# A change to a kernel

A Trainium2 kernel in Tile. Each change is traced through the code before it is run; then its result is given, and at the end why.

## The inputs

From the reference program:

~~~python
D_MODEL = 1024
BATCH = 1
SEQ = 256
DEPTH = 1
GRID_W = 64
CTX_LEN = 256
NA_HEADS = 8
NA_HEAD_DIM = 64
NA_WIDTH = NA_HEADS * NA_HEAD_DIM
WIN_H = 8
WIN_W = 16
NA_KEY_COLS = 2 * WIN_W
ML_HEADS = 4
ML_QK_DIM = 64
ML_V_DIM = 128
ML_QK_WIDTH = ML_HEADS * ML_QK_DIM
ML_WIDTH = ML_HEADS * ML_V_DIM
ML_CHUNK = 64
GATE_SOFTCAP = 15.0
ROPE_BASE = 10000.0
N_EXPERTS = 32
TOP_K = 4
D_EXPERT = D_MODEL
SWIGLU_ALPHA = 1.702
SWIGLU_LIMIT = 7.0
EXPERT_BLOCK = 128
NORM_EPS = 1e-6
NEG_INF = -1e30
CTX_SPLITS = (NA_WIDTH, NA_WIDTH, ML_QK_WIDTH, ML_WIDTH, 4 * ML_HEADS)
LAT_SPLITS = (NA_WIDTH, ML_QK_WIDTH, ML_WIDTH, D_MODEL, D_MODEL)
IN_SPLITS = CTX_SPLITS + LAT_SPLITS
N_CTX_COLS = 2 * NA_WIDTH + ML_QK_WIDTH + ML_WIDTH + 4 * ML_HEADS
N_IN_COLS = N_CTX_COLS + NA_WIDTH + ML_QK_WIDTH + ML_WIDTH + 2 * D_MODEL
DEPTH_2 = 2
CONV_DIM = 512
CONV_WIDTH = 3
RET_HEADS = 4
RET_HEAD_DIM = 128
RET_DIM = RET_HEADS * RET_HEAD_DIM
GLA_HEADS = 4
GLA_KEY_HEAD_DIM = 64
def setup_inputs(seed=0):
    out = dict(first_inputs(seed))
    for name, value in second_inputs(seed + 1).items():
        if name != "x":
            out[name + "_2"] = value
    return out
def setup_inputs(seed=0):
    import zlib
    import numpy as np
    out = dict(_drawn_inputs(seed))
    spreads = {}
    factors = {'g_ffn_post': 3.817, 'b_gate': 8.0, 'b_lin': 8.0, 'b_down': 8.0, 'gla_b_a_2': 3.249}
    for name, (base, spread) in spreads.items():
        noise = np.random.default_rng([zlib.crc32(name.encode()), seed]).standard_normal(out[name].shape)
        drawn = base * np.exp(spread * noise) if base else spread * noise
        out[name] = __import__('jax').numpy.asarray(drawn.astype(out[name].dtype))
    for name, factor in factors.items():
        out[name] = (out[name] * factor).astype(out[name].dtype)
    return out
~~~

## The kernel

This version passes the check below. Parts that the changes do not touch are left out, as marked.

~~~python
from contextlib import ExitStack
import numpy as np
import concourse.bass as bass
import concourse.tile as tile
from concourse import mybir
F32 = mybir.dt.float32
F32R = mybir.dt.float32r
BF16 = mybir.dt.bfloat16
I32 = mybir.dt.int32
U8 = mybir.dt.uint8
AF = mybir.ActivationFunctionType
ALU = mybir.AluOpType
AX = mybir.AxisListType
PSUM = bass.MemoryType.PSUM
P = 128
T = 256
D = 1024
# ... lines 18 to 20 left out
class Weights:
    def __init__(self, k, ahead):
        self.k, self.ahead = k, ahead
        self.items = []
        self.out = {}
        self.loaded = 0
        self.released = 0
        self.tiles = {}
        self.halves = []
        self.nsplit = 0
# ... lines 31 to 36 stand in the diff
        self.items.append((ap, split, pool or "raw"))
        if split:
            kk = ap.shape[1]
            for h in range(2):
                self.halves.append((i, h * kk // 2, kk // 2))
    def load(self):
        k = self.k
        while self.loaded < len(self.items) and not self.paused:
# ... lines 45 to 48 left out
            a, b = ap.shape[1], int(np.prod(ap.shape[2:]))
# ... lines 50 to 68 left out
    def borrow(self):
# ... lines 70 to 74 left out
        self.lent.append(t)
# ... lines 76 to 79 left out
    def split(self, upto, after=()):
        k, nc = self.k, self.k.nc
        n_new = 0
        while self.nsplit <= min(upto, len(self.halves) - 1):
            i, k0, kk = self.halves[self.nsplit]
            if i != self.released:
                break
            raw = self.take()
            n = raw.shape[2]
            hi = k.hl.tile([P, kk, n], F32R, tag="hi", name="hi")
            lo = k.hl.tile([P, kk, n], F32R, tag="lo", name="lo")
            with ExitStack() as order:
                for ins in after[min(len(after) - 1, n_new)] if after else ():
                    order.enter_context(k.tc.issue_after(ins))
                nc.scalar.activation(hi, raw[:, k0:k0 + kk, :], AF.Copy)
                nc.vector.tensor_tensor(lo, raw[:, k0:k0 + kk, :], hi.bitcast(F32), op=ALU.subtract)
            self.made[self.nsplit] = (hi, lo, kk, n)
            if k0 > 0:
                self.release()
            self.nsplit += 1
            n_new += 1
    def half(self):
        self.split(self.nused + self.ahead)
        r = self.made.pop(self.nused)
# ... lines 104 to 110 stand in the diff
class Kit:
    def __init__(self, ctx, tc, d, raw_bufs=4, ahead=2):
        self.ctx, self.tc, self.nc, self.d = ctx, tc, tc.nc, d
        self.const = ctx.enter_context(tc.tile_pool(name="const", bufs=1))
        self.psa = ctx.enter_context(tc.tile_pool(name="psa", bufs=2, space=PSUM))
        self.psb = ctx.enter_context(tc.tile_pool(name="psb", bufs=4, space=PSUM))
        self.pools = {"raw": (ctx.enter_context(tc.tile_pool(name="raw", bufs=raw_bufs)), raw_bufs)}
        self.small = ctx.enter_context(tc.tile_pool(name="small", bufs=4))
        self.hl = None
        self.w = Weights(self, ahead)
# ... lines 121 to 124 left out
    def pb(self, name="pb"):
        return self.psb.tile([P, 512], F32, tag="b", name=name)
    def mm(self, out, l, r, start, stop, skip=False):
        return self.nc.tensor.matmul(out, l, r, start=start, stop=stop, skip_group_check=skip)
# ... lines 129 to 142 left out
    def tok_half(self, ps, xh, xl, k0, half, tbs=(0, 1), first=False, last=False):
        hi, lo, kk, n = half
        for j in range(kk):
            for tb in tbs:
                s = slice(tb * P, tb * P + P)
# ... lines 148 to 151 left out
                for o, out in enumerate(outs):
                    c = slice(o * w, o * w + w)
                    self.mm(out, h, hi[:, j, c], f, False)
                    self.mm(out, h, lo[:, j, c], False, False)
                for o, out in enumerate(outs):
                    c = slice(o * w, o * w + w)
                    self.mm(out, l, hi[:, j, c], False, e)
    def feat_half(self, ps, xh, xl, k0, half, first=False, last=False):
        hi, lo, kk, n = half
        for j in range(kk):
            h, l = xh[:, k0 + j, :], xl[:, k0 + j, :]
            for c in range(n // P):
                s = slice(c * P, c * P + P)
                f, e = first and j == 0 and c == 0, last and j == kk - 1
                self.mm(ps[:, c, :], hi[:, j, s], h, f, False, skip=True)
                self.mm(ps[:, c, :], hi[:, j, s], l, False, False, skip=True)
                self.mm(ps[:, c, :], lo[:, j, s], h, False, e, skip=True)
    def tok_unit(self, xh, xl, nh=4):
        ps = self.pa("t")
# ... lines 171 to 179 left out
    def feat_unit(self, xh, xl, bank):
        ps = bank.rearrange("p (c t) -> p c t", c=2)
# ... lines 182 to 189 left out
    def rstd(self, ssq, n, cols=1):
        nc = self.nc
        ms = self.small.tile([P, cols], F32, tag="ms", name="ms")
        nc.vector.tensor_scalar(ms, ssq, 1.0 / n, EPS, op0=ALU.mult, op1=ALU.add)
        r = self.small.tile([P, cols], F32, tag="rs", name="rs")
        nc.gpsimd.tensor_tensor(r, ms, self.mhalf.to_broadcast([P, cols]), op=ALU.pow)
        return r
    def junk(self):
        return self.sc2.tile([P, 512], F32, tag="junk", name="junk", bufs=1)
# ... lines 199 to 207 left out
    def rms_rows(self, xs, junk):
        ssq = self.small.tile([P, 1], F32, tag="ssq", name="ssq")
        self.nc.scalar.activation(junk, xs, AF.Square, accum_out=ssq)
        return self.rstd(ssq, D)
    def split_to(self, hi, lo, src):
        a = self.nc.scalar.activation(hi, src, AF.Copy)
        b = self.nc.vector.tensor_tensor(lo, src, hi.bitcast(F32), op=ALU.subtract)
        return [a.ins, b.ins]
    def transpose4(self, name, src):
        pt = self.pb(name)
# ... lines 218 to 220 left out
def tables():
    f = np.float32
    i = np.arange(P)
    ident = np.eye(P, dtype=f)
    t = np.arange(T)
    tri = (t[None, :] >= i[:, None]).astype(f)
    dk = 128
    log_g = np.log(1.0 - 2.0 ** (-5.0 - np.arange(4)))
    diff = t[None, :] - i[:, None]
    decay = np.where(diff[None] >= 0, np.exp(log_g[:, None, None] * np.maximum(diff, 0)[None]), 0.0) * dk ** -0.5
    decay = np.ascontiguousarray(decay.transpose(1, 0, 2)).astype(f)
    half = 64
    freq = np.power(f(10000.0), -np.arange(half, dtype=f) / f(half)).astype(f)
# ... lines 234 to 240 stand in the diff
    ang = np.stack([(tok // 64).astype(f)[:, None] * inv, (tok % 64).astype(f)[:, None] * inv], 1)
    cos1 = np.repeat(np.cos(ang)[:, :, None, :], 2, 2)
    sin1 = np.stack([-np.sin(ang), np.sin(ang)], 2)
    rope = np.concatenate([cos1.reshape(2, P, 64), sin1.reshape(2, P, 64)], 0).astype(f)
    qc = 63 - i % 64
    kc = np.arange(64)
    cs = np.clip(qc - 8, 0, 48)
    window = np.where((kc[None] >= cs[:, None]) & (kc[None] < cs[:, None] + 16), 0.0, -1e30).astype(f)
    le = i[:, None] <= i[None, :]
    causal = np.where(np.stack([le, le.T], 1), 0.0, -1e30).astype(f)
# ... lines 251 to 257 stand in the diff
    it = c.tile([P, P + 2], F32, name="ident")
    nc.sync.dma_start(it, d["c_ident"])
    k.ident, k.sel = it[:, 0:P], it[:, P:P + 2]
    k.mhalf = c.tile([P, 1], F32, name="mhalf")
    nc.vector.memset(k.mhalf, -0.5)
    nc.scalar.activation(c.tile([P, 1], F32, name="warm"), k.mhalf, AF.Sigmoid)
def load_rest(k):
    nc, d, c = k.nc, k.d, k.const
    k.tri = c.tile([P, T], F32, name="tri")
    nc.sync.dma_start(k.tri, d["c_tri"])
    e = k.m1.tile([P, 576], F32, name="early")
    nc.sync.dma_start(e, d["c_early"])
    k.cos1 = e[:, 0:128].rearrange("p (b n) -> p b n", b=2)
    k.sin1 = e[:, 128:256].rearrange("p (b f a i) -> p b f a i", b=2, f=2, a=2)
    k.window = e[:, 256:320]
# ... lines 273 to 293 stand in the diff
NEG = -1e30
def weights1(d):
    ada = d["w_ada"][0]
    w_in = d["w_in"][0]
    def cond(i):
        if i < 4:
# ... lines 300 to 321 left out
def block1(k, x, ctx_in, free, ready):
    nc, d, m1, m1e = k.nc, k.d, k.m1, k.m1e
    st = {}
    bg = lambda g: (k.bg.append(g), g)[1]
    v = m1.tile([P, 100], F32, name="v1cols")
    off = {}
    def vectors(names, r0):
# ... lines 329 to 336 left out
        def finish():
            pt = k.pb("vT")
# ... lines 339 to 342 left out
    nc.sync.dma_start(ctx_in, d["ctx"][0].rearrange("(b p) d -> p b d", p=P))
# ... lines 344 to 346 left out
    nc.sync.dma_start(k.bgt, d["b_mlstm_gates"].rearrange("o k h -> o (k h)").to_broadcast([P, 16]))
# ... lines 348 to 355 left out
    for name, src in (("x", x), ("c", ctx_in)):
        xT = m1e.tile([P, 8, T], F32, tag="na_k" if name == "x" else "na_v", name="xnT")
        for tb in range(2):
            junk = k.scr.tile([P, D], F32, tag="s4", name="junk")
            rs = k.rms_rows(src[:, tb, :], junk)
            xn = k.scr.tile([P, D], F32, tag="s4", name="xn")
# ... lines 362 to 373 left out
    def cond(i):
        pm = k.pb("ada")
        for u in range(2):
            w = k.w.take()
            for j in range(4):
                k.mm(pm[32 * j:32 * j + 32, :], sc[:, 4 * u + j, :], w[:, j, :], u == 0, u == 1)
# ... lines 380 to 383 left out
        pt = k.pb("mT")
        for c in range(4):
            k.mm(pt[:, n * c:n * c + n], ms[:, c * P:c * P + P], k.sel[:, 0:n], True, True)
        if i < 4:
            b = b_ada[:, 0:16].rearrange("p (w c) -> p w c", w=2)[:, :, 2 * i:2 * i + 2].unsqueeze(3).to_broadcast([P, 2, 2, 2])
# ... lines 389 to 394 left out
    def modulate(q):
        sA = k.small.tile([P, 2, 2], F32, tag="sA", name="sA")
        g = col("g_mix_pre")[:, 2 * q:2 * q + 2].unsqueeze(2).to_broadcast([P, 2, 2])
        nc.vector.scalar_tensor_tensor(sA, mod[:, 1, 2 * q:2 * q + 2, :], 1.0, g, op0=ALU.add, op1=ALU.mult)
        for name, (hi, lo), w in (("x", hx, 0), ("c", hc, 1)):
# ... lines 400 to 407 left out
            s = (slice(None), slice(2 * q, 2 * q + 2))
# ... lines 409 to 431 left out
        ps = k.pa("u")
# ... lines 433 to 446 left out
        for tb in range(2):
# ... lines 448 to 537 left out
    ps = unit2(512)
# ... lines 539 to 546 left out
    ps = unit2(256)
# ... lines 548 to 551 left out
    def mlstm():
# ... lines 553 to 602 left out
        for tb in range(2):
            sq = k.sc2.tile([P, 4, P], F32, tag="s2", name="sq")
# ... lines 605 to 614 left out
        for tb in range(2):
# ... lines 616 to 628 left out
        ps = k.feat_unit(hx[0], hx[1], pt[:, i, :])
# ... lines 630 to 632 left out
    for i in range(2):
        pt = k.pa("ak")
        k.mid = lambda: cond(7 + i)
        for j in range(2):
            half = k.w.half()
            k.middle(j == 0)
            for b, (hi, lo) in enumerate((hx, hc)):
# ... lines 640 to 651 left out
    def na_bias(c):
        bt = m1e.tile([P, 2, 6, 64], F32, tag="bias", name="bias", bufs=2)
        src = d["rpb"]
        for par in range(2):
            for h in range(2):
                base = (2 * c + h) * 465 + (4 + par) * 31 + 15 - 63
                ap = bass.AP(src.tensor, src.offset + base, [[1, 64], [31, 6], [1, 64]])
                nc.sync.dma_start(bt[64 * par:64 * par + 64, h], ap)
        b2 = bt.rearrange("p h r c -> p (h r) c")
        nc.gpsimd.tensor_tensor(b2, b2, k.window.unsqueeze(1).to_broadcast([P, 12, 64]), op=ALU.add)
        return bt
    def attention():
        bt = na_bias(0)
        for c in range(4):
            pT = [m1e.tile([P, 4, T], F32, tag="w4", name="pT", bufs=2) for _ in range(2)]
            nb = None
            for qt in range(2):
                t = slice(qt * P, qt * P + P)
                ps = [k.pb("as"), k.pb("as")]
                for par in range(2):
                    q = slice(64 * par, 64 * par + 64)
                    k.mm(ps[par], aq[q, c, t], ak[q, c, :], True, True)
                pr = []
                for par in range(2):
                    loc = ps[par][:, 0:T].rearrange("p (r c) -> p r c", r=4)
                    nc.vector.tensor_tensor(loc, loc, bt[:, par, 2 - 2 * qt:6 - 2 * qt, :], op=ALU.add)
                    mx = k.small.tile([P, 1], F32, tag="mx", name="mx")
                    nc.vector.tensor_reduce(mx, ps[par], axis=AX.X, op=ALU.max, negate=True)
                    p = m1e.tile([P, 512], F32, tag="r2", name="p", bufs=4)
                    den = k.small.tile([P, 1], F32, tag="pd", name="pd")
                    nc.scalar.activation(p, ps[par], AF.Exp, bias=mx, accum_out=den)
                    nc.vector.reciprocal(den, den)
                    nc.vector.tensor_scalar(p, p, den, None, op0=ALU.mult)
                    pr.append(p)
                yield
                for par in range(2):
                    pt = k.transpose4("pT", pr[par])
                    if par:
                        nc.vector.tensor_copy(pT[par][:, :, t][:, :, ::-1], pt)
                    else:
                        nc.scalar.copy(pT[par][:, :, t][:, :, ::-1], pt)
# ... lines 693 to 695 left out
            po = k.pb("ao")
            for b in range(4):
                for par in range(2):
                    k.mm(po[64 * par:64 * par + 64, 0:T], av[:, b, (2 * c + par) * 64:(2 * c + par) * 64 + 64], pT[par][:, b, :], b == 0, b == 3)
# ... lines 700 to 703 left out
    merged = m1.tile([P, 2, D], F32, tag="v1", name="merged")
    om = st["om"]
    for h in range(2):
        k.mid = lambda: cond(10 + h)
        ps = unit2(512)
        sg = m1.tile([P, 2, 512], F32, tag="so", name="sg")
        nc.scalar.activation(sg, ps, AF.Sigmoid)
        ps = k.tok_unit(om[0], om[1], 2)
        nc.vector.tensor_tensor(merged[:, :, h * 512:h * 512 + 512], sg, ps, op=ALU.mult)
    sgs = []
    for h in range(2):
        ps = unit2(512)
        sg = m1.tile([P, 2, 512], F32, tag="hm" if h else "ml_kT", name="sga")
        nc.scalar.activation(sg, ps, AF.Sigmoid)
        sgs.append(sg)
# ... lines 719 to 723 left out
    def m_T(h):
        for tb in range(2):
            pt = k.transpose4("mTp", merged[:, tb, 512 * h:512 * h + 512])
            s = (slice(None), slice(4 * h, 4 * h + 4), slice(tb * P, tb * P + P))
            k.split_to(mT[0][s], mT[1][s], pt)
            yield
    def gain(n, c0, dst, dg):
        gv = k.small.tile([P, 8], F32, tag="gv", name="gv")
        nc.vector.tensor_tensor(gv, mod2[:, c0:c0 + 8], col(n), op=ALU.mult)
        nc.vector.tensor_tensor(dg, k.ident.unsqueeze(1).to_broadcast([P, 8, P]), gv.unsqueeze(2).to_broadcast([P, 8, P]), op=ALU.mult)
        def product():
            for h in range(2):
                ps = k.pb("gain")
                k.mm(ps, k.tri[:, P:T], dg[:, 4 * h:4 * h + 4, :].rearrange("p a b -> p (a b)"), True, True)
# ... lines 738 to 740 left out
    gain("g_mix_post", 0, gm, k.scr.tile([P, 8, P], F32, tag="s4", name="dg"))()
    one = k.small.tile([P, 1], F32, tag="one", name="one")
    nc.scalar.activation(one, gm[:, 0:1], AF.Exp, scale=0.0)
    for h in range(2):
        ps = k.tok_unit(oT[0], oT[1], 2)
        nc.vector.tensor_tensor(sgs[h], sgs[h], ps, op=ALU.mult)
        mh = merged[:, :, h * 512:h * 512 + 512]
# ... lines 748 to 750 left out
    gain_f = gain("g_ffn_post", 24, k.gf, m1.tile([P, 8, P], F32, tag="ml_kT", name="dgf"))
# ... lines 752 to 763 left out
    for tb in range(2):
# ... lines 765 to 767 left out
        if tb:
            ins = ready(0)
            with k.tc.issue_after(ins):
                gain_f()
        norms(k, accs[tb], gm, x[:, tb, :])
    ready(1)
def norms(k, ps, gain, xs, tb=0, g=None, pair=None):
    nc = k.nc
# ... lines 776 to 784 stand in the diff
        nc.vector.scalar_tensor_tensor(xs[:, c], u[:, c], rs, xs[:, c], op0=ALU.mult, op1=ALU.add)
        if pair:
            sq = nc.scalar.activation(k.junk(), xs[:, c], AF.Square, accum_out=s[:, h:h + 1])
    if not pair:
        return
    rs = k.rstd2(s)
    xg = []
    for c in cols:
        t = k.sc2.tile([P, 512], F32, tag="s2", name="xg")
        ins = nc.vector.scalar_tensor_tensor(t, xs[:, c], rs, g[:, c], op0=ALU.mult, op1=ALU.mult)
        xg.append(t)
    chain = [ins.ins, sq.ins]
    def transposes():
        for h in range(2):
            q = (slice(None), slice(4 * h, 4 * h + 4), slice(tb * P, tb * P + P))
# ... lines 800 to 802 left out
NE = 32
CAP = 64
def weights_moe(d):
    def blocks(w):
        return [w[2 * i * P:2 * i * P + 2 * P, :].rearrange("(k p) n -> p k n", p=P) for i in range(4)]
    wg, wl, wd = d["w_gate"][0], d["w_lin"][0], d["w_down"][0]
    out = []
    for e in range(NE):
        out += blocks(wg[e]) + blocks(wl[e])
        if e:
            out += blocks(wd[e - 1])
    return out + blocks(wd[NE - 1])
# ... lines 815 to 821 left out
def setup_moe(k, mc):
# ... lines 823 to 826 left out
    nc.sync.dma_start(br, d["b_router"][0:1, :].to_broadcast([P, NE]))
# ... lines 828 to 830 left out
    nc.vector.tensor_tensor(k.wr, wr, k.fA.unsqueeze(2).to_broadcast([P, 8, NE]), op=ALU.mult)
    pl = k.pb("cB")
    for c in range(8):
        k.mm(pl[:, 0:NE], k.fB[:, c:c + 1].to_broadcast([P, P]), wr[:, c, :], c == 0, c == 7)
# ... lines 835 to 837 left out
    nc.vector.tensor_copy(k.bsel, k.bself)
    out = []
    for n in ("b_gate", "b_lin"):
        b = k.scr.tile([96, D], F32, tag="s4", name="b3")
# ... lines 842 to 851 left out
        out.append(b3)
    k.bg_, k.bl_ = out
class Router:
# ... lines 855 to 863 left out
        self.sums = {}
    def transposed(self, tb, xs, xT):
        k, nc = self.k, self.k.nc
        s = k.small.tile([P, 2], F32, tag="ssq2", name="ssq2")
        for q in range(2):
            h = slice(512 * q, 512 * q + 512)
            pt = k.transpose4("hT", xs[:, h])
            nc.vector.tensor_copy(xT[:, 4 * q:4 * q + 4, :], pt)
            nc.scalar.activation(k.junk(), xs[:, h], AF.Square, accum_out=s[:, q:q + 1])
        pl = k.pb("lg")
        for c in range(8):
            ins = k.mm(pl[:, 0:NE], xT[:, c, :], k.wr[:, c, :], c == 0, c == 7)
        self.sums[tb] = s, pl
        return ins.ins
# ... lines 878 to 890 left out
        for tb in range(2):
# ... lines 892 to 900 left out
    def places(self):
        k, nc = self.k, self.k.nc
        mask = self.mask
        pr = k.pb("rk")
        ones = k.tri[:, P:T]
        k.mm(pr[:, 0:32], k.tri[:, 0:P], mask[:, 0, :], True, True)
        k.mm(pr[:, 32:64], ones, mask[:, 0, :], True, False)
        k.mm(pr[:, 32:64], k.tri[:, 0:P], mask[:, 1, :], False, True)
        nc.vector.tensor_tensor(self.rank, mask, pr[:, 0:64].rearrange("p (b e) -> p b e", b=2), op=ALU.mult)
    def counts(self):
        k, nc = self.k, self.k.nc
        pr = k.pb("cnt")
        ones = k.tri[:, P:T]
        for tb in range(2):
            k.mm(pr[:, 0:32], ones, self.mask[:, tb, :], tb == 0, tb == 1)
# ... lines 916 to 929 left out
def moe(k, me, x, ro, sg, sb, between, pauses):
# ... lines 931 to 934 left out
        for tb in range(2):
# ... lines 936 to 941 left out
    def onehots(g):
        oh = me.tile([P, 2, 4, CAP], F32, tag="oh", name="oh", bufs=2)
        ow = k.scr.tile([P, 2, 4, 2, CAP], F32, tag="s4", name="ow")
        xg = me.tile([P, 8, 4 * CAP], F32, tag="xg", name="xg", bufs=2)
        step = gather(k, xg, x, oh.rearrange("p b e s -> p b (e s)"), sg, sb, 4 * CAP)
        def places(lo, hi):
            sh = [P, 2, hi - lo, CAP]
# ... lines 949 to 969 left out
        ps = k.pb(name)
# ... lines 971 to 990 left out
        ps = product(lambda c: aT[:, c % 4, c // 4, :], "dn", pause=pause)
# ... lines 992 to 995 left out
        for tb in range(2):
# ... lines 997 to 1003 left out
    def ahead(q):
# ... lines 1005 to 1096 left out
        for tb in range(2):
# ... lines 1098 to 1105 left out
        for tb in range(2):
# ... lines 1107 to 1131 left out
        ps = product("w_down", lambda c: aT[:, c % 4, c // 4, :])
        nc.scalar.activation(tb_, ps, AF.Copy)
        for tb in range(2):
# ... lines 1135 to 1140 left out
for _n, _s in (("cu", 512), ("cb", 512), ("cc", 512), ("rq", 512), ("rk", 512), ("rv", 512), ("rg", 512),
               ("gq", 256), ("gk", 256), ("gv", 512), ("gr", 512), ("ga", 16),
# ... lines 1143 to 1145 left out
def weights2(d, l):
# ... lines 1147 to 1158 left out
    out += feat_in("gq") + feat_in("gk") + tok_in("gv")
# ... lines 1160 to 1169 left out
    for i in range(nf):
        out += [feat(g, i * 256), feat(u, i * 256)]
        if i:
            out.append(down[i - 1])
    out.append(down[nf - 1])
    return out
def setup2(k, me):
# ... lines 1177 to 1181 left out
    for l in range(2):
# ... lines 1183 to 1190 left out
        k.off2.append(off)
    pt = k.pb("rowsT")
# ... lines 1193 to 1195 left out
    tmp = k.scr.tile([P, 4, 2, 64], F32, tag="s4", name="angles")
# ... lines 1197 to 1200 left out
    ang = tmp[:, 0]
    for b in range(2):
        nc.vector.tensor_scalar(ang[:, b, :], k.freq2, pos[:, b:b + 1], None, op0=ALU.mult)
    k.cos2 = c.tile([P, 2, 64], F32, name="cos2")
    k.sin2 = c.tile([P, 2, 2, 64], F32, name="sin2")
    two_pi = 2.0 * np.pi
    c1 = 6.28125
    c2 = float((np.float32(two_pi - c1).view(np.uint32) & np.uint32(0xFFFFF000)).view(np.float32))
    c3 = float(np.float32(two_pi - c1 - c2))
    lim = float(np.float32(3.1415925))
    for shift, out in ((0.0, k.sin2[:, :, 1, :]), (0.25, k.cos2)):
        n_i = k.sc2.tile([P, 2, 64], I32, tag="s2", name="n_i")
        nc.vector.tensor_scalar(n_i, ang, 1.0 / two_pi, shift, op0=ALU.mult, op1=ALU.add)
        n_f = tmp[:, 1]
        nc.vector.tensor_copy(n_f, n_i)
        rr = tmp[:, 2]
# ... lines 1217 to 1219 left out
        if shift:
            nc.vector.tensor_scalar(rr, rr, np.pi / 2, None, op0=ALU.add)
# ... lines 1222 to 1226 left out
def layer2(k, l, x, hT, last):
    nc, d, mx = k.nc, k.d, k.mx
    off, cols = k.off2[l], k.cols2
    (hh, hl), chain, tr = hT
    st = {}
    wga = mx.tile([P, 8, 32], F32, tag="wga", name="wga")
    nc.gpsimd.memset(wga, 0.0)
    wa2 = mx.tile([P, 256], F32, tag="wa2", name="wa2")
# ... lines 1235 to 1238 left out
    ba = mx.tile([P, 256], F32, tag="ba", name="ba")
    nc.sync.dma_start(ba, d["gla_b_a_2"][l:l + 1, :].to_broadcast([P, 256]))
    npost = mx.tile([P, D], F32, tag="npost", name="npost")
    nc.sync.dma_start(npost, d["norm_mix_post_2"][l:l + 1, :].to_broadcast([P, D]))
    gpre = mx.tile([P, D], F32, tag="gpre", name="gpre")
    nc.sync.dma_start(gpre, d["norm_ffn_pre_2"][l:l + 1, :].to_broadcast([P, D]))
    def rotate(ps, name):
        for tb in range(2):
            qs = mx.tile([P, 4, 2, 64], F32, tag="q2d", name="qs", bufs=2)
            nc.scalar.activation(qs, ps[:, tb, :].rearrange("p (h a f) -> p h a f", h=4, a=2), AF.Copy)
            ro = mx.tile([P, 4, 2, 64], F32, tag="q2e", name="ro", bufs=2)
            for a in range(2):
                nc.gpsimd.tensor_tensor(ro[:, :, a, :], qs[:, :, 1 - a, :],
                                        k.sin2[:, tb, a, :].unsqueeze(1).to_broadcast([P, 4, 64]), op=ALU.mult)
            q8 = qs.rearrange("p h a f -> p (h a) f")
            nc.vector.tensor_tensor(q8, q8, k.cos2[:, tb, :].unsqueeze(1).to_broadcast([P, 8, 64]), op=ALU.mult)
            nc.vector.tensor_tensor(qs, qs, ro, op=ALU.add)
            st[name, tb] = qs
    def heads_T(name, dst, tag):
        t = mx.tile([P, 4, T], F32, tag=tag, name=dst)
        yield
        for tb in range(2):
# ... lines 1261 to 1264 left out
    def copy_tok(ps, tag):
        t = mx.tile([P, 2, 512], F32, tag=tag, name=tag)
        nc.scalar.activation(t, ps, AF.Copy)
        return t
    def pv(S, v, name):
        py = [k.pb(name), k.pb(name)]
        for h in range(4):
            o = slice(h * P, h * P + P)
            s00, s01, s11 = S(h)
            k.mm(py[0][:, o], s00, v[:, 0, o], True, True)
            k.mm(py[1][:, o], s01, v[:, 0, o], True, False)
            k.mm(py[1][:, o], s11, v[:, 1, o], False, True)
        return py
# ... lines 1278 to 1288 stand in the diff
            if h % 2:
                yield
        py = pv(lambda h: (S[h][:, 0:P], S[h][:, P:T], S[h][:, T:T + P]), rv, "ry")
        for tb in range(2):
            y = mx.tile([P, 512], F32, tag="y", name="yr", bufs=2)
            p4 = py[tb].rearrange("p (h v) -> p h v", h=4)
# ... lines 1295 to 1298 left out
            nc.vector.tensor_tensor(y.rearrange("p (h v) -> p h v", h=4), p4, m2.unsqueeze(2).to_broadcast([P, 4, P]), op=ALU.subtract)
            st["yb", tb] = y
        yield
    def gla_gate():
        pg = k.pb("ga")
        n = 0
        for i in range(2):
            for src in (hh, hl):
                for j in range(4):
# ... lines 1308 to 1326 stand in the diff
        pg = k.pb("GT")
        for c in range(2):
            o = 256 * c
            k.mm(pg[:, o:o + 256], la[:, 0, c * P:c * P + P], k.tri, True, False)
            k.mm(pg[:, o + P:o + 256], la[:, 1, c * P:c * P + P], k.tri[:, 0:P], False, True)
        GT = mx.tile([P, 2, T], F32, tag="GT", name="GT")
# ... lines 1333 to 1335 left out
    def gla_chain():
        gq, gk, gv, GT = st["gq"], st["gk"], st["gv"], st["GT"]
        S = mx.tile([P, 2, 4, P], F32, tag="q4a", name="gS")
        So = mx.tile([P, 2, 2, P], F32, tag="q2o", name="gSo")
        def z_level(n):
# ... lines 1341 to 1344 left out
            df = mx.tile([P, 2, T], F32, tag="q2d", name="df", bufs=2)
            d4 = v(df)
            nc.gpsimd.tensor_tensor(d4, g4, g4[:, :, m - 1:m].to_broadcast([P, 2 * T // n, n]), op=ALU.subtract)
            nc.scalar.activation(d4[:, :, 0:m], d4[:, :, 0:m], AF.Exp, scale=-1.0 / 16.0)
            nc.scalar.activation(d4[:, :, m:n], d4[:, :, m:n], AF.Exp, scale=1.0 / 16.0)
            z = mx.tile([P, 2, T], F32, tag="q2e", name="zl", bufs=2)
            z4 = v(z)
# ... lines 1352 to 1370 stand in the diff
        for i, n in enumerate(LEVELS):
            zn = z_level(LEVELS[i + 1]) if i + 1 < len(LEVELS) else None
            if n == T:
                ps = [k.pb("go"), k.pb("go")]
                for c in range(2):
                    for par in range(2):
                        q = slice(64 * par, 64 * par + 64)
                        k.mm(ps[par][:, c * P:c * P + P], z[q, c, 0:P], z[q, c, P:T], True, True)
# ... lines 1379 to 1388 stand in the diff
            yield
        py = pv(lambda h: (S[:, h % 2, h // 2 * 2, :], So[:, h % 2, h // 2, :], S[:, h % 2, h // 2 * 2 + 1, :]), gv, "gy")
        for tb in range(2):
            y = mx.tile([P, 512], F32, tag="y", name="yg", bufs=2)
            nc.scalar.activation(y, py[tb], AF.Copy)
            st["yc", tb] = y
        yield
    def finish(name, sz, gcol, pair):
        yh, yl = pair
        for tb in range(2):
            y = st[name, tb]
            y4 = y.rearrange("p (h v) -> p h v", h=4)
            sq = k.sc2.tile([P, 4, P], F32, tag="s2", name="sq")
            nc.scalar.activation(sq, y4, AF.Square)
            s2 = k.small.tile([P, 4], F32, tag="hs", name="hs")
            nc.vector.tensor_reduce(s2, sq, axis=AX.X, op=ALU.add)
            rs = k.rstd(s2, P, 4)
            nc.vector.tensor_tensor(y4, y4, rs.unsqueeze(2).to_broadcast([P, 4, P]), op=ALU.mult)
# ... lines 1407 to 1409 left out
        for tb in range(2):
            pt = k.transpose4("yT", st.pop((name, tb)))
            yT = k.sc2.tile([P, 4, P], F32, tag="s2", name="yT")
            nc.vector.tensor_tensor(yT, pt, gcol.unsqueeze(2).to_broadcast([P, 4, P]), op=ALU.mult)
            s = (slice(None), slice(None), slice(tb * P, tb * P + P))
# ... lines 1415 to 1417 left out
    def y_pair():
        return (mx.tile([P, 4, T], F32R, tag="yh", name="yh"), mx.tile([P, 4, T], F32R, tag="yl", name="yl"))
    def bg(g):
        k.bg.append(g)
        return g
    hv = k.w.hold(4, chain)
    ps = k.pa("t")
    for tb in range(2):
        if tb:
            tr()
        for i in range(4):
            k.tok_half({tb: [ps[:, tb, :]]}, hh, hl, 2 * i, hv[i], tbs=(tb,), first=i == 0, last=i == 3)
    rotate(ps, "rq")
    g = bg(heads_T("rq", "qT", "q4a"))
    ps = k.tok_unit(hh, hl)
# ... lines 1433 to 1435 left out
    ps = k.tok_unit(hh, hl)
# ... lines 1437 to 1439 left out
    zc = mx.tile([P, 4, T + 2], F32, tag="sg", name="zc")
    nc.gpsimd.memset(zc[:, :, 0:2], 0.0)
    for step in range(3):
        pt = k.pa("cv")
        if step == 2:
            ya = y_pair()
        for i in range(2):
            ps = k.feat_unit(hh, hl, pt[:, i, :])
            z2 = zc[:, 2 * i:2 * i + 2, 2:]
            if step == 0:
                nc.scalar.activation(z2, ps, AF.Copy)
            elif step == 1:
                nc.vector.tensor_tensor(z2, z2, ps, op=ALU.mult)
            else:
# ... lines 1454 to 1460 stand in the diff
                    nc.vector.tensor_tensor(cv, cv, ps[:, c, :], op=ALU.mult)
                    k.split_to(ya[0][:, j, :], ya[1][:, j, :], cv)
    k.drain(g_ret)
    g = bg(gla_gate())
    gqk = mx.tile([P, 2, 2, T], F32, tag="q4b", name="gqk")
    pt = k.pa("gqk")
    nc.scalar.activation(gqk[:, 0], k.feat_unit(hh, hl, pt[:, 0, :]), AF.Copy, scale=0.125)
    nc.scalar.activation(gqk[:, 1], k.feat_unit(hh, hl, pt[:, 1, :]), AF.Copy)
    st["gq"], st["gk"] = gqk[:, 0], gqk[:, 1]
    ps = k.tok_unit(hh, hl)
# ... lines 1471 to 1473 left out
    merged = mx.tile([P, 2, D], F32, tag="merged", name="merged")
    def gated(pair, first=False, wait=None, between=None):
        yh, yl = pair
        for h in range(2):
            ps = k.tok_unit(hh, hl)
            sg = mx.tile([P, 2, 512], F32, tag="sg", name="sg")
# ... lines 1480 to 1483 left out
            m = merged[:, :, h * 512:h * 512 + 512]
# ... lines 1485 to 1491 left out
    def silu_unit():
        ps = k.tok_unit(hh, hl)
        sz = mx.tile([P, 2, 512], F32, tag="sz", name="sz")
        nc.scalar.activation(sz, ps, AF.Sigmoid)
        nc.vector.tensor_tensor(sz, sz, ps, op=ALU.mult)
# ... lines 1497 to 1501 left out
    g = bg(finish("yb", sz, cols[:, o:o + 4], yb))
    gated(yb, wait=g)
# ... lines 1504 to 1507 left out
    g = bg(finish("yc", sz, cols[:, o:o + 4], yc))
    mT = x_pair(k, "mT")
    def m_T(h):
        for tb in range(2):
            pt = k.transpose4("mTp", merged[:, tb, 512 * h:512 * h + 512])
            s = (slice(None), slice(4 * h, 4 * h + 4), slice(tb * P, tb * P + P))
            k.split_to(mT[0][s], mT[1][s], pt)
            yield
    gated(yc, wait=g, between=lambda: bg(m_T(0)))
# ... lines 1517 to 1527 left out
    for tb in range(2):
# ... lines 1529 to 1532 left out
        if tb == 0:
            chain = tr()
    fpost = mx.tile([P, D], F32, tag="npost", name="fpost")
    nc.sync.dma_start(fpost, d["norm_ffn_post_2"][l:l + 1, :].to_broadcast([P, D]))
    if last is None:
        nc.sync.dma_start(gpre, d["norm_mix_pre_2"][l + 1:l + 2, :].to_broadcast([P, D]))
    nf = d["w_ffn_gate_2"].shape[2] // 256
# ... lines 1540 to 1546 stand in the diff
        nc.vector.tensor_tensor(fs, fs, pg, op=ALU.mult)
        nc.vector.tensor_tensor(fs, fs, pu, op=ALU.mult)
        return fs
    prev = a_pair()
    hv = k.w.hold(4, chain)
    fss = []
    for tb in range(2):
        if tb:
            tr()
        ps = k.pb("fgu")
# ... lines 1557 to 1559 left out
        fss.append(swiglu([P, 256], ps[:, 0:256], ps[:, 256:512]))
    def first_T(pair):
        for tb in range(2):
            yield
            pt = k.pb("fT")
            for j in range(2):
                nc.tensor.transpose(pt[:, j * P:j * P + P], fss[tb][:, j * P:j * P + P], k.ident)
            q = (slice(None), slice(None), slice(tb * P, tb * P + P))
# ... lines 1568 to 1573 left out
    for i in range(1, nf):
        pg = k.feat_unit(xp[0], xp[1], k.pb("fg"))
        pu = k.feat_unit(xp[0], xp[1], k.pb("fu"))
# ... lines 1577 to 1585 left out
    for tb in range(2):
        for j, pr in enumerate((prev, pair)):
# ... lines 1588 to 1596 left out
def program(tc, d, out):
    nc = tc.nc
    with ExitStack() as ctx:
        k = Kit(ctx, tc, d, raw_bufs=RAW["raw"], ahead=1)
        for ap, split in weights1(d):
            k.w.add(ap, split=split)
        turn = [n for n in RAW for _ in range(RAW[n])]
        for i, ap in enumerate(weights_moe(d)):
            k.w.add(ap, split=False, pool=turn[i % len(turn)])
# ... lines 1606 to 1612 left out
        k.scr = ctx.enter_context(tc.tile_pool(name="scr", bufs=2))
        k.sc2 = ctx.enter_context(tc.tile_pool(name="sc2", bufs=3))
        load_early(k)
        for tb in range(2):
            nc.sync.dma_start(x[:, tb, :], d["x"][0, tb * P:tb * P + P, :])
        def pool(stack, name, bufs=1, **kw):
            return stack.enter_context(tc.tile_pool(name=name, bufs=bufs, **kw))
        mo, mo2 = ExitStack(), ExitStack()
        with ExitStack() as c1:
            k.xt = pool(c1, "xt1", 2)
            k.hl = pool(c1, "hl1", 3)
# ... lines 1624 to 1628 left out
            def free():
                early.close()
                k.c2 = pool(ctx, "c2", side="right", reuse_waits="tile")
                k.mc = pool(mo, "mc", side="right", reuse_waits="tile")
                k.pools["raw2"] = (pool(mo, "raw2", RAW["raw2"], side="right", reuse_waits="tile"), RAW["raw2"])
# ... lines 1634 to 1646 left out
        me = pool(mo2, "me", reuse_waits="tile")
        k.pools["raw3"] = (pool(mo2, "raw3", RAW["raw3"], reuse_waits="tile"), RAW["raw3"])
        k.w.load()
        def setup(acc):
            ro.counts()
            load3(k, k.scr)
# ... lines 1653 to 1661 stand in the diff
            if tb == 0:
                chain = tr()
        mo.close()
        k.mx = pool(ctx, "mx", reuse_waits="tile")
        def last(tb):
            nc.sync.dma_start(out[0, tb * P:tb * P + P, :], x[:, tb, :])
# ... lines 1668 to 1670 left out
_INS = ['x', 'c', 'ctx', 'c_ctx', 'w_ada', 'b_ada', 'g_mix_pre', 'g_mix_post', 'g_ffn_pre', 'g_ffn_post', 'w_in',
# ... lines 1672 to 1676 left out
def kernel(**inputs):
# ... lines 1678 to 1681 left out
    given = {n: np.ascontiguousarray(inputs[n]) for n in _INS}
    given.update(tables())
    for n, a in given.items():
        arrays[f"in_{n}_dram"] = a
        views[n] = nc.dram_tensor(f"in_{n}_dram", a.shape, mybir.dt.from_np(a.dtype), kind="ExternalInput").ap()
# ... lines 1687 to 1691 left out
~~~

## The check

Each version is built for the chip and then run in the instruction-level simulator with its race detector on. The run must end, and the outputs must be finite and agree with the reference within bounds. A version can fail by a data race, a semaphore race, a deadlock, NaN or inf, wrong values, a read of memory that it has not written, or a refusal by the build. The simulator fills memory that was never written with NaN and refuses most reads of bytes that still belong to an earlier tile. Tile gives a tile its slot at its first write; tiles of one tag take their slots in the order in which the code first writes them, while other ready work may be reordered; a deadlock over slots is found when the kernel is built. The race detector takes semaphore waits and drains, with what follows from them, as order. Queue order serves between TensorE's matmuls and transposes, except in the row-tile case below; on another engine it does not order a compute instruction's write after an earlier compute instruction's read, whatever the distance. It also counts as data races, when nothing orders them, two engines on one PSUM bank and 32-partition quadrant, reads included; two matmuls from different row tiles of one tiling mode into one bank and quadrant; and two Pool instructions in which different Q7 cores both read or both write the same 16 partitions, the cores being counted from each operand's start partition. A wait on an engine's compute instruction covers its earlier compute instructions. Most reads of SBUF or PSUM bytes last written under another tensor's name are refused, padding included.

## Change 1, to the kernel above

~~~diff
--- before.py
+++ after.py
@@ -31,6 +31,7 @@
         self.nused = 0
         self.made = {}
         self.paused = False
+        self.spare = 0
         self.lent = []
     def add(self, ap, split=True, pool=None):
         i = len(self.items)
@@ -104,7 +105,7 @@
         self.nused += 1
         return r
     def hold(self, n, after=()):
-        self.split(self.nused + n - 1, after)
+        self.split(self.nused + n - 1 + self.spare, after)
         r = [self.made.pop(self.nused + i) for i in range(n)]
         self.nused += n
         return r
@@ -234,7 +235,7 @@
     lm = []
     for n in (128, 64, 32, 16, 8, 4, 2):
         same = (i[:, None] // n) == (i[None, :] // n)
-        lm.append(same & (i[:, None] % n < n // 2) & (i[None, :] % n >= n // 2))
+        lm.append((same & (i[:, None] % n < n // 2))[:, i % n >= n // 2])
     lmask = np.stack(lm, 1).astype(f)
     inv = np.power(f(10000.0), -np.arange(16, dtype=f) / f(16)).astype(f)
     tok = np.arange(T)
@@ -251,7 +252,7 @@
     sel = (i[:, None] % 32 == np.arange(2)[None]).astype(f)
     early = np.concatenate([rope.transpose(1, 0, 2).reshape(P, 256), window, causal.reshape(P, 256)], 1)
     return dict(c_early=early, c_ident=np.concatenate([ident, sel], 1), c_tri=tri, c_decay=decay.reshape(P, 4 * T), c_freq2=np.tile(freq, (P, 1)),
-                c_lmask=lmask.reshape(P, 7 * P), c_iota=np.tile(np.arange(65, dtype=f), (P, 1)),
+                c_lmask=lmask.reshape(P, 7 * 64), c_iota=np.tile(np.arange(65, dtype=f), (P, 1)),
                 c_bsel=np.tile(np.eye(32, dtype=f), (3, 1)))
 def load_early(k):
     nc, d, c = k.nc, k.d, k.const
@@ -273,21 +274,21 @@
     k.causal = e[:, 320:576].rearrange("p (w t) -> p w t", w=2)
 def load_late(k, c, tmp):
     nc, d = k.nc, k.d
-    k.iota = c.tile([P, 65], F32, name="iota")
+    k.iota = tmp.tile([P, 65], F32, name="iota")
     nc.sync.dma_start(k.iota, d["c_iota"])
     k.iota1 = k.iota[:, 1:65]
-    k.bself = c.tile([96, 32], F32, name="bself")
+    k.bself = tmp.tile([96, 32], F32, name="bself")
     nc.sync.dma_start(k.bself, d["c_bsel"])
-    k.freq2 = c.tile([P, 64], F32, name="freq2")
+    k.freq2 = tmp.tile([P, 64], F32, name="freq2")
     nc.sync.dma_start(k.freq2, d["c_freq2"])
     k.decay = c.tile([P, 4, T], F32, name="decay")
     nc.sync.dma_start(k.decay, d["c_decay"].rearrange("p (h t) -> p h t", h=4))
-    k.lmask = c.tile([P, 7, P], U8, name="lmask")
+    k.lmask = c.tile([P, 7, 64], U8, name="lmask")
 def load3(k, tmp):
     nc, d = k.nc, k.d
     k.gpre = k.mc.tile([P, D], F32, tag="bd", name="gpre")
     nc.gpsimd.dma_start(k.gpre, d["norm_mix_pre_2"][0:1, :].to_broadcast([P, D]))
-    lm = tmp.tile([P, 7, P], F32, tag="s4", name="lm")
+    lm = tmp.tile([P, 7, 64], F32, tag="s4", name="lm")
     nc.gpsimd.dma_start(lm, d["c_lmask"].rearrange("p (l t) -> p l t", l=7))
     nc.vector.tensor_copy(k.lmask, lm)
 C1 = dict(na_k=0, na_v=512, ml_k=1024, ml_v=1280, ml_g=1792, na_q=1808, ml_q=2320, ml_o=2576, gate_na=3088, gate_ml=4112)
@@ -776,9 +777,12 @@
     cols = [slice(512 * h, 512 * h + 512) for h in range(2)]
     s = k.small.tile([P, 2], F32, tag="ssq2", name="ssq2")
     u = k.scr.tile([P, D], F32, tag="s4", name="u")
-    for h, c in enumerate(cols):
-        nc.scalar.activation(k.junk(), ps[:, h, :], AF.Square, accum_out=s[:, h:h + 1])
-        nc.vector.tensor_tensor(u[:, c], ps[:, h, :], gain[:, c], op=ALU.mult)
+    sq, us = [], []
+    for h in range(2):
+        sq.append(nc.scalar.activation(k.junk(), ps[:, h, :], AF.Square, accum_out=s[:, h:h + 1]).ins)
+        c = cols[1 - h]
+        us.append(nc.vector.tensor_tensor(u[:, c], ps[:, 1 - h, :], gain[:, c], op=ALU.mult).ins)
+        k.tc.declare_no_dep(us[h], sq[h], reason="other bank")
     rs = k.rstd2(s)
     s = k.small.tile([P, 2], F32, tag="ssq2", name="ssq2")
     for h, c in enumerate(cols):
@@ -1278,11 +1282,12 @@
     def ret_chain():
         qT, kT, rv = st["qT"], st["kT"], st["rv"]
         S = []
+        sds = mx.tile([P, 4, 384], F32, tag="merged", name="sds")
         for h in range(4):
             ps = k.pb("rS")
             k.mm(ps[:, 0:256], kT[:, h, 0:P], qT[:, h, :], True, True)
             k.mm(ps[:, 256:384], kT[:, h, P:T], qT[:, h, P:T], True, True)
-            sd = mx.tile([P, 384], F32, tag="q2f", name="sd", bufs=4)
+            sd = sds[:, h, :]
             nc.vector.tensor_tensor(sd[:, 0:256], ps[:, 0:256], k.decay[:, h, :], op=ALU.mult)
             nc.vector.tensor_tensor(sd[:, 256:384], ps[:, 256:384], k.decay[:, h, 0:P], op=ALU.mult)
             S.append(sd)
@@ -1308,19 +1313,19 @@
                     nc.tensor.matmul(pg[32 * j:32 * j + 32, 0:T], wga[:, 4 * i + j, :], src[:, 4 * i + j, :].bitcast(F32),
                                      start=n == 0, stop=n == 3)
                 n += 1
-        gaT = mx.tile([P, T], F32, tag="gaT", name="gaT")
+        gaT = mx.tile([P, T], F32, tag="q2o", name="gaT")
         nc.scalar.activation(gaT, pg[:, 0:T], AF.Copy)
         yield
         pl = k.pb("gl")
         for tb in range(2):
             k.mm(pl[:, tb * 256:tb * 256 + 256], gaT[:, tb * P:tb * P + P], wa2, True, True)
-        z = mx.tile([P, 2, 256], F32, tag="q2f", name="z", bufs=4)
+        z = mx.tile([P, 2, 256], F32, tag="q2f", name="z", bufs=3)
         nc.vector.tensor_tensor(z, pl.rearrange("p (b n) -> p b n", b=2), ba.unsqueeze(1).to_broadcast([P, 2, 256]), op=ALU.add)
-        e = mx.tile([P, 2, 256], F32, tag="q2f", name="e", bufs=4)
+        e = mx.tile([P, 2, 256], F32, tag="q2f", name="e", bufs=3)
         nc.vector.scalar_tensor_tensor(e, z, -1.0, z, op0=ALU.mult, op1=ALU.min)
         nc.scalar.activation(e, e, AF.Exp)
         nc.scalar.activation(e, e, AF.Ln, bias=1.0)
-        la = mx.tile([P, 2, 256], F32, tag="q2f", name="la", bufs=4)
+        la = mx.tile([P, 2, 256], F32, tag="q2f", name="la", bufs=3)
         nc.vector.scalar_tensor_tensor(la, z, 0.0, e, op0=ALU.min, op1=ALU.subtract)
         yield
         yield
@@ -1352,19 +1357,29 @@
             nc.vector.tensor_tensor(z4[:, :, 0:m], d4[:, :, 0:m], v(gk)[:, :, 0:m], op=ALU.mult)
             nc.vector.tensor_tensor(z4[:, :, m:n], d4[:, :, m:n], v(gq)[:, :, m:n], op=ALU.mult)
             return z
-        def blocks(a, b):
+        def blocks(z, n):
+            m = n // 2
             ps = [k.pb("gs"), k.pb("gs")]
             for c in range(2):
                 for tb in range(2):
                     for par in range(2):
                         q = slice(64 * par, 64 * par + 64)
-                        o = (2 * c + tb) * P
-                        s = slice(tb * P, tb * P + P)
-                        k.mm(ps[par][:, o:o + P], a[q, c, s], b[q, c, s], True, True)
+                        o = (2 * c + tb) * 64
+                        zs = z[q, c, tb * P:tb * P + P]
+                        k.mm(ps[par][:, o:o + 64].rearrange("p (b j) -> p b j", j=m), zs,
+                             zs.rearrange("p (b n) -> p b n", n=n)[:, :, m:n], True, True)
             return ps
-        ps = blocks(gk, gq)
+        qk = mx.tile([P, 2, T], F32, tag="q2d", name="qk", bufs=2)
+        nc.gpsimd.tensor_tensor(qk, gq, gk, op=ALU.mult)
+        pd = k.pb("gd")
+        for c in range(2):
+            for tb in range(2):
+                for par in range(2):
+                    q = slice(64 * par, 64 * par + 64)
+                    o = 4 * par + 2 * c + tb
+                    k.mm(pd[:, o:o + 1], qk[q, c, tb * P:tb * P + P], k.tri[q, P:P + 1], True, True)
         for par in range(2):
-            nc.vector.tensor_tensor(S[:, par], ps[par].rearrange("p (a t) -> p a t", a=4),
+            nc.vector.tensor_tensor(S[:, par], pd[:, 4 * par:4 * par + 4].unsqueeze(2).to_broadcast([P, 4, P]),
                                     k.ident.unsqueeze(1).to_broadcast([P, 4, P]), op=ALU.mult)
         z = z_level(LEVELS[0])
         yield
@@ -1379,10 +1394,13 @@
                 for par in range(2):
                     nc.scalar.activation(So[:, par], ps[par][:, 0:256].rearrange("p (c t) -> p c t", c=2), AF.Copy)
             else:
-                ps = blocks(z, z)
-                m = k.lmask[:, i - 1, :].unsqueeze(1).to_broadcast([P, 4, P])
+                ps = blocks(z, n)
+                m = n // 2
+                lm = k.lmask[:, i - 1, :].unsqueeze(1).to_broadcast([P, 4, 64])
                 for par in range(2):
-                    nc.vector.copy_predicated(S[:, par], m, ps[par].rearrange("p (a t) -> p a t", a=4))
+                    Sr = S[:, par].rearrange("p a (b n) -> p a b n", n=n)[:, :, :, m:n]
+                    sh = lambda ap: ap.rearrange("p a (b j) -> p a b j", j=m)
+                    nc.vector.copy_predicated(Sr, sh(lm), sh(ps[par][:, 0:256].rearrange("p (a t) -> p a t", a=4)))
             z = zn
             yield
         while "yb_done" not in st:
@@ -1454,7 +1472,7 @@
                 for c in range(2):
                     j = 2 * i + c
                     w = [cols[:, off["conv"] + 4 * t + j:off["conv"] + 4 * t + j + 1] for t in range(3)]
-                    cv = mx.tile([P, T], F32, tag="cv", name="cv", bufs=2)
+                    cv = mx.tile([P, T], F32, tag="q2d", name="cv", bufs=2)
                     nc.vector.tensor_scalar(cv, zc[:, j, 0:T], w[0], None, op0=ALU.mult)
                     nc.vector.scalar_tensor_tensor(cv, zc[:, j, 1:T + 1], w[1], cv, op0=ALU.mult, op1=ALU.add)
                     nc.vector.scalar_tensor_tensor(cv, zc[:, j, 2:T + 2], w[2], cv, op0=ALU.mult, op1=ALU.add)
@@ -1540,7 +1558,7 @@
     accs = [k.pa("f0"), k.pa("f1")]
     outs = {tb: [accs[tb][:, 0, :], accs[tb][:, 1, :]] for tb in range(2)}
     def a_pair():
-        return (mx.tile([P, 2, T], F32R, tag="q2e", name="ah", bufs=2), mx.tile([P, 2, T], F32R, tag="q2f", name="al", bufs=4))
+        return (mx.tile([P, 2, T], F32R, tag="q2e", name="ah", bufs=2), mx.tile([P, 2, T], F32R, tag="q2f", name="al", bufs=3))
     def swiglu(n, pg, pu):
         fs = mx.tile(n, F32, tag="q2d", name="fs", bufs=2)
         nc.scalar.activation(fs, pg, AF.Sigmoid)
@@ -1653,9 +1671,9 @@
             setup2(k, me)
         acc = moe(k, me, x, ro, k.fA, k.fB, {1: setup, 3: lambda acc: overflow(k, me, x, ro, k.fA, k.fB, acc)}, (3,))
         mo2.close()
-        k.w.ahead = 2
+        k.w.ahead, k.w.spare = 3, 1
         k.xt = pool(ctx, "xt2", 2, reuse_waits="tile")
-        k.hl = pool(ctx, "hl2", 4, reuse_waits="tile")
+        k.hl = pool(ctx, "hl2", 5, reuse_waits="tile")
         hT = x_pair(k, "h")
         for tb in range(2):
             tr = norms(k, acc[tb], k.gf, x[:, tb, :], tb, k.gpre, hT)
~~~

### Trace

1. Hunks in order.
- a. `self.spare = 0`; `hold` splits `self.spare` halves further ahead (tags hi, lo in `k.hl`).
- b. `tables`: `lmask` keeps only columns with `i % n >= n // 2`, shape [P,7,64]; `c_lmask` is 7*64 wide.
- c. `load_late`: `iota`, `bself`, `freq2` move from pool `c` to `tmp`; `k.lmask` and `lm` shrink to 64 columns.
- d. `norms`: ScalarE squares bank h while VectorE reads bank 1-h; `declare_no_dep(us[h], sq[h])`.
- e. `ret_chain`: four `sd` tiles become slices of `sds`, tag "merged".
- f. `gla_gate`: `gaT` takes tag "q2o"; tag "q2f" goes from 4 to 3 bufs.
- g. `gla_chain`: `blocks(z, n)` computes 64 columns per block; the diagonal comes from `qk` (tag "q2d") and one PSUM tile `pd`.
- h. `copy_predicated` writes the strided view `Sr`.
- i. `cv` takes tag "q2d"; `al` has 3 bufs.
- j. `ahead, spare = 3, 1`; pool `hl2` has 5 bufs.

2. Hunks a and j, slots of `hl2`. `hold(4, chain)` runs `split(nused + 4 - 1 + 1)`, so halves nused..nused+4 exist: 5 hi and 5 lo, against 5 bufs. Before, it was 4 against 4. `half()` with ahead 3 keeps nused..nused+3, four halves. Directly after a hold, `half()` asks for up to nused+3 while the four held halves may still be read; the new ones wait for release of slots whose matmuls need only earlier splits. No cycle arises. `break` at `i != self.released` only shortens the run-ahead.

3. Hunk j, space. A half is [P, 2, 512] F32R = 4096 B per tag, so the fifth buffer adds 8192 B. Freed: q2f one slot of 2048 B, `gaT` 1024 B, `cv` 2×1024 B, `lmask` 896−448 = 448 B, and iota 260 + bself 128 + freq2 256 = 644 B before padding. The sum is 6212 B, leaving about 2 KiB of growth. The total cannot be formed, since many pools are left out.

4. Hunk b and c. For n = 128 the selector `i % 128 >= 64` keeps 64 columns; for n = 2 it keeps the 64 odd columns. Every level gives [128, 64], and 7*64 matches `lm` and `k.lmask`. Column order is block b, then offset j in the upper half, the order of `"p (b j) -> p b j", j=m`. The caller of `load_late` and the pool passed as `tmp` are left out; `freq2` is read in `setup2`, `bself` in `setup_moe`, `iota` in the expert part.

5. Hunk d. Trip h=0: ScalarE reads `ps[:, 0, :]`, VectorE reads `ps[:, 1, :]`. Trip h=1: ScalarE reads `ps[:, 1, :]`, VectorE reads `ps[:, 0, :]`. Each slice is 512 fp32 = 2048 B, one bank, so the pairs released by `declare_no_dep` sit in different banks. The same-bank pairs are (sq[0], us[1]) on bank 0 and (us[0], sq[1]) on bank 1; no line releases them, so the tracker keeps them ordered. `u[:, cols[1-h]]` takes `ps[:, 1-h]` and `gain[:, cols[1-h]]`, indices agree, and `s[:, h]` still gets bank h. This holds.

6. Hunk e. `sds` is 4×384×4 = 6144 B, under the 8192 B of `merged` [P,2,D]. `sds` is first written in `ret_chain`, which `k.drain(g_ret)` finishes before `merged` is created and written in `gated`. Its readers are the `pv` matmuls inside the same generator. In layer 1, `sds` waits for layer 0's `merged`, last read by `m_T`. Each `sd[:, 0:384]` is written before `pv` reads it.

7. Hunk f. `gaT` is 1024 B; `So` [P,2,2,P] is 2048 B under the same tag with one slot. `gaT` is read by the `pl` matmuls in `gla_gate`; `So` is first written at level n == T of `gla_chain`, which needs `st["GT"]`, made later in `gla_gate`. The order is forward. For q2f: `z`, `e`, `la` are live together at `scalar_tensor_tensor(la, z, 0.0, e, ...)`, three tiles in three slots. `al` has `prev` and `pair` live, two of three.

8. Hunk i, tag q2d with two slots. `qs` for rq and rk are read by `heads_T`, and `ret_chain` needs `qT`, `kT`. The `cv` tiles come at step 2 of the conv loop, after `g_ret` is started. The drains in lines 1433 to 1439 are left out. Each `cv` is released by `split_to`, so the two slots rotate. `qk` is written once, then read by the `pd` matmuls before `df` of `z_level(LEVELS[0])` takes the other slot.

9. Hunk g, `blocks`. `ps = [k.pb("gs"), k.pb("gs")]`, and par picks the tile: par 0 has operands on partitions 0..63, par 1 on 64..127, each row tile into its own bank. Offsets o = 0, 64, 128, 192. For n = 128, m = 64, the moving operand is `zs[:, 0, 64:128]`; for n = 2 it is the odd columns, [64, 64, 1], and the output is [128, 64, 1]. `start=True` on each matmul clears bits only, and nothing accumulates. Values equal the old upper-half columns.

10. Hunk h. `Sr` selects `[:, :, :, m:n]` of each n-block, shape [P, 4, 128/n, m]; mask and source are rearranged to the same. The old mask was zero on the lower halves, so the written set is unchanged. One PSUM tensor input only. `ps[par][:, 0:256]` is fully written by the four matmuls.

11. Hunk g, the diagonal. `qk = gq * gk` on GpSimd, all SBUF, all from partition 0. `k.tri[q, P:P+1]` is ones, since t = 128 ≥ i for all i ≤ 127. The product gives Σ over 64 key rows, the diagonal of the old `blocks(gk, gq)`. The index `o = 4*par + 2*c + tb` matches `pd[:, 4*par:4*par+4]` and a = 2c+tb. Values are right.

12. Do those matmuls collide? `pd = k.pb("gd")` is one [P,512] tile, one bank. The inner loop runs par: first matmul `qk[0:64, 0, 0:128]`, row tile at 0, output `pd[:, 0:1]`; second `qk[64:128, 0, 0:128]`, row tile at 64, output `pd[:, 4:5]`. Then columns 1 and 5, 2 and 6, last 3 and 7. All have K = 64, M = 128, one tiling mode, and write all four quadrants of the same bank. The Trainium skill, "TensorE: Matmul & The Clock Gate", says the row tile follows the operands' start partition and that such tiles run concurrently. The Trainium skill, "PSUM — Partial Sum Buffer", says different row tiles may not reach one bank at the same time, and measured silent wrong sums at 1–2 columns. Tile gives two TensorE instructions queue order only; the columns are disjoint, and no line puts a wait between par 0 and par 1. The removed code used `ps[par]`, two banks; that separation is gone. This is a data race by the check's rule.

13. Weighing. The `pd` matmuls of step 12 are unordered across row tiles on every schedule, met in layer 0's `gla_chain`. A build refusal would come earlier: space (step 3), the strided matmul and `copy_predicated` views, or a slot cycle, but no printed line shows one. The `tmp` lifetimes rest on unseen lines. The forecast is a data race on bank `pd` between row tiles 0 and 64.

Verdict before the run: it fails with a data race (chance of passing: 10 in 100).

### Result

The version failed with a data race.

~~~text
PsumBankConflict: PSUM bank conflict (core 0): PE WRITE(gd_7969) and the earlier PE WRITE(gd_7969) both use PSUM bank 7, partitions 0-31, and nothing orders them: the earlier instruction is PE instruction #4451 and engine PE is only synchronized with PE instructions through #4389. PSUM collision: two Tensor Engine matmuls from different row tiles (stationary operands at SBUF partitions 0 and 64, tiling mode 64x128) write the same PSUM bank quadrant (partitions 0-127 and 0-127) without ordering. The PE array runs different row tiles of one tiling mode concurrently; on trn2 this is NRT error 1004 (PSUM_COLLISION) at 4 or more fp32 columns per matmul and silently wrong sums at 1-2 columns.
Prior Instruction I-7970 :  PE Matmult wait:S[Pool_49]>=52 out=[dt.float32@gd_7969_set:[[512, 128], [1, 1]]] in=[dt.float32@tri_127_set+128:[[256, 64], [1, 1]], dt.float32@qk_7967_set:[[512, 64], [1, 128]]] start_tensor_calc=True stop_tensor_calc=True tile_size=(64, 128) tile_position=(0, 0) 
Current Instruction I-7971 :  PE Matmult out=[dt.float32@gd_7969_set+4:[[512, 128], [1, 1]]] in=[dt.float32@tri_127_set+16512:[[256, 64], [1, 1]], dt.float32@qk_7967_set+32768:[[512, 64], [1, 128]]] start_tensor_calc=True stop_tensor_calc=True tile_size=(64, 128) tile_position=(64, 0) 
~~~

## Trying a fix

Step 12 found it. The message's gd_7969 is `pd`: I-7970 reads qk at partition 0 and writes column 0, I-7971 reads partition 64 and writes +4 bytes, column 1 of tb 1 or 4 of par 1 alike being the same bank 7. Each row tile needs its own bank.

~~~diff
--- before.py
+++ after.py
@@ -1372,13 +1372,13 @@
         qk = mx.tile([P, 2, T], F32, tag="q2d", name="qk", bufs=2)
         nc.gpsimd.tensor_tensor(qk, gq, gk, op=ALU.mult)
-        pd = k.pb("gd")
+        pd = [k.pb("gd"), k.pb("gd")]
         for c in range(2):
             for tb in range(2):
                 for par in range(2):
                     q = slice(64 * par, 64 * par + 64)
-                    o = 4 * par + 2 * c + tb
-                    k.mm(pd[:, o:o + 1], qk[q, c, tb * P:tb * P + P], k.tri[q, P:P + 1], True, True)
+                    o = 2 * c + tb
+                    k.mm(pd[par][:, o:o + 1], qk[q, c, tb * P:tb * P + P], k.tri[q, P:P + 1], True, True)
         for par in range(2):
-            nc.vector.tensor_tensor(S[:, par], pd[:, 4 * par:4 * par + 4].unsqueeze(2).to_broadcast([P, 4, P]),
+            nc.vector.tensor_tensor(S[:, par], pd[par][:, 0:4].unsqueeze(2).to_broadcast([P, 4, P]),
                                     k.ident.unsqueeze(1).to_broadcast([P, 4, P]), op=ALU.mult)
         z = z_level(LEVELS[0])
~~~

Par 0 and par 1 now write separate live tiles, hence separate banks, and `S[:, par]` reads the matching four columns. Two `psb` tiles are taken at this point, as the removed `blocks(gk, gq)` did, so slot demand returns to the old count and SBUF use does not change. What remains is a fault later in the run that the first one hid, such as in the strided `copy_predicated` or the unseen `tmp` lifetimes; none is visible. Chance of passing: 87 in 100.

The patched version passed the check.

The run confirms the cure: each row tile now writes its own bank, with no wait added and the 64-column blocks kept (not run on a chip). It gives up the single `pd` tile, taking a second `psb` slot. The cause misreads "+4 bytes, column 1 of tb 1": the message's offsets count elements, as `+16512` = 64 × 256 + 128 on `tri` shows, so `+4` is column 4, par 1, tb 0.

## Why change 1 failed

The rule that decides the case is in the Trainium skill, "PSUM — Partial Sum Buffer": different row tiles may not access one bank at the same time, and software must synchronize them. Disjoint columns do not help. Before the change, `ps[par]` in `blocks(gk, gq)` gave each row tile its own tile.

A chip would be harmed: the page reports silently wrong sums at 1-2 columns per matmul, and these write one (this kernel on a chip: not run).

The trace in hindsight. The forecast was right, and step 12 decided it: it holds, down to the first pair of matmuls. Steps 3, 4 and 8 rested on left-out lines (pool totals, the pool passed as `tmp`, the drains); step 5 rested on the tracker keeping same-bank pairs ordered. The patched version alters only the `pd` lines, so for the check it settles space, slot cycles, the `tmp` lifetimes, the released pairs in `norms` and the strided matmul and `copy_predicated` views.

To carry over. When a change gathers small matmul results into columns of one PSUM tile, check the start partition of each matmul's operands. Matmuls from different row tiles of one tiling mode (here 0 and 64) that write the same quadrants need separate banks, or a wait or an explicit drain between them, even with disjoint columns.
